# A change to a kernel

A Trainium2 kernel in Tile for eight cores. Each change is traced through the code before it is run; then its result is given, and at the end why.

## The inputs

From the reference program:

~~~python
D_MODEL = 2048
BATCH = 1
SEQ = 256
DEPTH = 1
MIX_WIDTH = D_MODEL
RWKV_HEAD_DIM = 64
RWKV_WIDTH = MIX_WIDTH // 2
RWKV_HEADS = RWKV_WIDTH // RWKV_HEAD_DIM
DECAY_LORA = 64
AAA_LORA = 64
GATE_LORA = 160
DIFF_HEAD_DIM = 64
DIFF_V_DIM = 2 * DIFF_HEAD_DIM
DIFF_WIDTH = MIX_WIDTH // 2
DIFF_HEADS = DIFF_WIDTH // DIFF_V_DIM
DIFF_QK_WIDTH = 2 * DIFF_HEADS * DIFF_HEAD_DIM
Q_BLOCK = 128
ROPE_THETA = 10000.0
D_FF = ((8 * D_MODEL // 3 + 255) // 256) * 256
N_BRANCHES = 2
NORM_EPS = 1e-6
RWKV_GN_EPS = 64e-5
SUBLN_EPS = 1e-5
RWKV_SEG_SIZES = (RWKV_WIDTH, RWKV_WIDTH, RWKV_WIDTH, DECAY_LORA, DECAY_LORA, AAA_LORA, AAA_LORA, GATE_LORA)
RWKV_COLS = sum(RWKV_SEG_SIZES)
DIFF_COLS = 2 * DIFF_QK_WIDTH + DIFF_WIDTH
GATE_COLS = N_BRANCHES * D_MODEL
IN_COLS = RWKV_COLS + DIFF_COLS + GATE_COLS
kernel_name = 'hybrid_rwkv7_diffattn_macaron_encoder'
~~~

The reference program's inputs, by name, type and shape, before any split over the cores:

~~~text
x: bfloat16 [1, 256, 2048]
ffn1_pre_g: bfloat16 [1, 2048]
ffn1_w_gu: bfloat16 [1, 2048, 11264]
ffn1_w_down: bfloat16 [1, 5632, 2048]
ffn1_post_g: bfloat16 [1, 2048]
mix_pre_g: bfloat16 [1, 2048]
w_in: bfloat16 [1, 2048, 10656]
mu_prev: bfloat16 [1, 3488]
mu_next: bfloat16 [1, 3488]
w0: bfloat16 [1, 2, 1024]
w_up: bfloat16 [1, 2, 64, 1024]
a0: bfloat16 [1, 2, 1024]
a_up: bfloat16 [1, 2, 64, 1024]
g_up: bfloat16 [1, 160, 1024]
k_k: bfloat16 [1, 1024]
k_a: bfloat16 [1, 1024]
r_k: bfloat16 [1, 16, 64]
gn_w: bfloat16 [1, 1024]
gn_b: bfloat16 [1, 1024]
lambda_q1: bfloat16 [1, 64]
lambda_k1: bfloat16 [1, 64]
lambda_q2: bfloat16 [1, 64]
lambda_k2: bfloat16 [1, 64]
subln_g: bfloat16 [1, 128]
w_branch_a: bfloat16 [1, 1024, 2048]
w_branch_b: bfloat16 [1, 1024, 2048]
w_out: bfloat16 [1, 2048, 2048]
mix_post_g: bfloat16 [1, 2048]
ffn2_pre_g: bfloat16 [1, 2048]
ffn2_w_gu: bfloat16 [1, 2048, 11264]
ffn2_w_down: bfloat16 [1, 5632, 2048]
ffn2_post_g: bfloat16 [1, 2048]
~~~

## The kernel

This version passes the check below. Parts that the changes do not touch are left out, as marked.

~~~python
import math
import numpy as np
import ml_dtypes
import concourse.bass as bass
import concourse.tile as tile
from concourse import mybir
from concourse.expressions import smin
BF = mybir.dt.bfloat16
F32 = mybir.dt.float32
A = mybir.AluOpType
AF = mybir.ActivationFunctionType
G8 = [list(range(8))]
DFF = 5632
FC = 704
RW = 3488
TH = math.exp(-0.5)
def input_shard_spec():
    c8 = ("core_a", "core_b", "hbm")
    return {
        "ffn1_w_down": (None, c8, None),
        "ffn2_w_down": (None, c8, None),
        "w_out": (None, c8, None),
# ... lines 23 to 34 left out
    }
def _bf(a):
    return np.ascontiguousarray(a.astype(ml_dtypes.bfloat16))
def _consts():
    p = np.arange(128)
    ident = np.eye(128)
# ... lines 41 to 51 left out
    half = 32
# ... lines 53 to 61 left out
        same = hs[:, None] == ht[None, :]
# ... lines 63 to 67 left out
    for d in range(2):
        q = np.arange(128)
        ht, t = q // 64, q % 64
        same = hs[:, None] == ht[None, :]
        for l in range(6):
            b = 1 << l
            blk = (s[:, None] // (2 * b)) == (t[None, :] // (2 * b))
            so, to = (s[:, None] // b) % 2, (t[None, :] // b) % 2
            m = same & blk & ((so == 0) & (to == 1) if d == 0 else (so == 1) & (to == 0))
            lev.append(m.astype(np.float64))
    lev = np.concatenate(lev, 1)
    late = _bf(np.concatenate([hblk, cen, perm, cos, sin, smask, lev], 1))
    return early, late
K = 1024
SPAN = {
    "early": (544, 0, 14), "rowsA": (256, 0, 0), "rowsP": (256, 0, 0), "gp": (64, 0, 0), "gv": (384, 0, 14), "onesf": (512, 0, 0), "onesr": (512, 0, 4),
    "xt0": (4 * K, 0, 0), "xt1": (4 * K, 0, 0), "xo": (4 * K, 0, 1), "xg": (8 * K, 0, 0), "junk": (4 * K, 0, 0),
    "R1": (K, 0, 1), "hres0": (K, 0, 14), "hres1": (K, 0, 14), "hm1": (3 * K, 0, 12), "lnr": (K, 0, 0),
    "wgu1": (44 * K, 0, 1), "wdn1": (20 * K, 0, 1),
    "wl": (2 * K, 0, 3), "wkk": (4 * K, 0, 3), "wr": (4 * K, 0, 3), "wv": (4 * K, 0, 3),
    "wq2": (4 * K, 0, 4), "wk2": (4 * K, 0, 4), "wv2": (4 * K, 0, 4), "wga": (8 * K, 0, 8), "wgb": (8 * K, 0, 8),
    "wba": (4 * K, 0, 8), "wbb": (4 * K, 0, 8), "wo": (8 * K, 0, 9),
    "late": (6400, 0, 8), "rowsB": (256, 0, 3), "bv": (128, 0, 8), "wup": (512, 0, 4), "aup": (512, 0, 4),
    "gup": (K, 0, 8), "lamt": (512, 0, 3), "nlam": (32, 3, 8),
    "send0": (4 * K, 1, 2), "send1": (4 * K, 1, 2), "recv0": (4 * K, 2, 2), "recv1": (4 * K, 2, 2),
    "uall0": (4 * K, 2, 8), "uall1": (4 * K, 2, 8),
    "lsh": (K, 3, 3), "lmine": (512, 3, 3), "lo": (4 * K, 3, 8), "kS": (K, 3, 4), "rS": (K, 3, 7), "vS": (K, 3, 7),
    "alz": (2 * K, 0, 5), "bez": (2 * K, 0, 5), "kaz": (2 * K, 0, 5), "vz": (K, 0, 5),
    "ksq": (512, 3, 4), "kn": (K, 3, 4), "kkn": (K, 3, 4), "the": (2 * K, 3, 4), "thw": (K, 3, 4),
    "sg": (2 * K, 4, 4), "aa": (2 * K, 4, 4), "cs": (2 * K, 4, 4), "cm": (2 * K, 4, 4), "cx": (2 * K, 4, 4),
    "ea": (2 * K, 4, 4), "eb": (2 * K, 4, 4), "er": (2 * K, 4, 4), "kd": (2 * K, 4, 7), "bb": (2 * K, 4, 4),
    "dm": (32, 4, 7), "rho": (K, 4, 7), "bs": (K, 4, 7), "bsb": (512, 4, 7), "bon": (K, 4, 8),
    "alT": (2 * K, 5, 7), "beT": (2 * K, 5, 7), "kaT": (2 * K, 5, 7), "vT": (K, 5, 7), "sc": (6 * K, 5, 7),
    "NL1": (2 * K, 5, 6), "NL2": (2 * K, 5, 6), "NL3": (2 * K, 5, 6), "NL4": (2 * K, 5, 6), "NL5": (2 * K, 5, 6),
    "Pm0": (2 * K, 5, 7), "Pm1": (2 * K, 5, 7), "Tm0": (2 * K, 5, 7), "Tm1": (2 * K, 5, 7),
    "RA": (2 * K, 5, 7), "Uz": (2 * K, 7, 7), "Wz": (2 * K, 7, 7), "Qz": (K, 7, 7), "Ph": (K, 7, 7), "St": (1536, 7, 7),
    "sgg": (4 * K, 4, 8), "sgb": (2 * K, 4, 8), "gg": (K, 4, 8), "ob": (512, 7, 8), "osq": (512, 7, 8), "yt": (K, 7, 8),
    "ya": (512, 7, 8), "yaall": (4 * K, 8, 8), "yball": (4 * K, 4, 8),
    "rawq": (512, 3, 8), "rawk": (512, 3, 8), "rtq": (K, 3, 8), "rtk": (K, 3, 8), "ruq": (K, 3, 8), "ruk": (K, 3, 8),
    "ropeq": (512, 3, 8), "ropek": (512, 3, 8), "v2": (512, 3, 8), "v2T": (512, 3, 8), "amT": (K, 3, 8),
    "ysq": (512, 3, 8), "yb": (512, 3, 8), "gta": (2 * K, 3, 8), "gtb": (2 * K, 3, 8), "mT": (K, 8, 9),
    "wgu2": (44 * K, 6, 11), "wdn2": (20 * K, 8, 12),
    "sendm0": (4 * K, 9, 10), "sendm1": (4 * K, 9, 10), "recvm0": (4 * K, 10, 10), "recvm1": (4 * K, 10, 10),
    "uallm0": (4 * K, 10, 11), "uallm1": (4 * K, 10, 11),
    "wd5": (4 * K, 0, 12),
    "sendf0": (4 * K, 12, 13), "sendf1": (4 * K, 12, 13), "recvf0": (4 * K, 13, 13), "recvf1": (4 * K, 13, 13),
    "fa0": (4 * K, 13, 14), "fa1": (4 * K, 13, 14),
}
def _place(order):
    placed, off = [], {}
    for n in order:
        b, s, e = SPAN[n]
        b = (b + 31) // 32 * 32
        o = 0
        moved = True
        while moved:
            moved = False
            for po, pb, ps, pe in placed:
                if ps <= e and s <= pe and po < o + b and o < po + pb:
                    o = po + pb
                    moved = True
        placed.append((o, b, s, e))
        off[n] = o
    return off, max(p[0] + p[1] for p in placed)
def _pack():
    rng = np.random.default_rng(0)
    names = sorted(SPAN, key=lambda n: (-SPAN[n][0], SPAN[n][1]))
    best = _place(names)
    rank = {n: i for i, n in enumerate(names)}
    for _ in range(60):
        r2 = {n: rank[n] + rng.normal() * 8 for n in names}
        cand = _place(sorted(names, key=lambda n: r2[n]))
        if cand[1] < best[1]:
            best, rank = cand, r2
    return best
def kernel(tc, ins, outs):
    nc = tc.nc
    V, S, T, GP, SY = nc.vector, nc.scalar, nc.tensor, nc.gpsimd, nc.sync
# ... lines 146 to 149 left out
    pid = SY.partition_id()
    offs, _ = _pack()
    with tc.sbuf_pool(name="per", bufs=1) as per, tc.sbuf_pool(name="wk", bufs=2) as wk, tc.psum_pool(
        name="ps", bufs=8
    ) as pp:
        def bank(dtype=F32):
            n = 512 if dtype == F32 else 1024
            return pp.tile([128, n], dtype, name="bk", tag="bk")
        def tl(shape, dtype, name, at=None):
            return per.tile(shape, dtype, name=name, offset=offs[at or name])
        def wt(shape, dtype, tag, bufs=None):
            kw = {} if bufs is None else {"bufs": bufs}
            return wk.tile(shape, dtype, name=tag, tag=tag, **kw)
        S.preload_act_table_set("natural_log_exp_and_others")
        chain = []
        def wload(o, i):
            ins_ = SY.dma_start(out=o, in_=i)
            if len(chain) >= 4:
                tc.add_manual_dep(
                    ins_.ins,
                    chain[-4].ins.name,
                    mybir.DependencyInfo(mybir.DependencyClass.Sync, mybir.DependencyReason.DATA),
                    reason="load pacing",
                )
            chain.append(ins_)
            return ins_
# ... lines 176 to 180 left out
        S.dma_start(out=early[:], in_=early_d[:])
# ... lines 182 to 184 left out
        S.dma_start(out=rowsP[:], in_=ins["ffn1_pre_g"][0].rearrange("(c p) -> c p", p=128))
        GP.memset(rowsA[0:16, :], 0.0)
        for i, n in enumerate(["", "ffn1_post_g", "mix_pre_g", "mix_post_g", "ffn2_pre_g", "ffn2_post_g"]):
# ... lines 188 to 191 left out
            )
        def load_gu(nm, tname, after=None):
            w = ins[nm][0]
            wt_ = tl([128, 16, 1408], BF, tname)
# ... lines 196 to 215 left out
        GP.memset(wd5[64:128, :], 0.0)
        def load_dn(nm, tname, after=None):
            w = ins[nm][0]
            wd = tl([128, 5, 2048], BF, tname)
            for k in range(5):
                i_ = wload(wd[:, k, :], w[k * 128 : (k + 1) * 128, :])
                if after is not None and k == 0:
                    hold(i_, after)
            wload(wd5[0:64, :], w[640:704, :])
            return [wd[:, k, :] for k in range(5)] + [wd5[:]]
        def hold(i_, after):
            tc.add_manual_dep(
                i_.ins,
                after.ins.name,
                mybir.DependencyInfo(mybir.DependencyClass.Sync, mybir.DependencyReason.DATA),
                reason="load held back",
            )
        wgu1 = load_gu("ffn1_w_gu", "wgu1")
        wdn1 = load_dn("ffn1_w_down", "wdn1")
        xo = tl([32, 2048], BF, "xo")
        for h in range(2):
            wload(xo[h * 16 : (h + 1) * 16, :], x2[bass.ds(pid * 16 + h * 128, 16), :])
        win = ins["w_in"][0]
        def wcols(tag, start, n):
            w_ = tl([128, 16, n], BF, tag)
            for k in range(0, 16, 8):
                wload(
                    w_[:, k : k + 8, :],
                    win[k * 128 : (k + 8) * 128, bass.ds(start, n)].rearrange("(k p) c -> p k c", p=128),
                )
            return w_
        lstart = smin(pid * 64, pid * 32 + 128)
        wl = wcols("wl", lstart + 3072, 64)
        wkk = wcols("wkk", pid * 128 + 1024, 128)
        wr = wcols("wr", pid * 128, 128)
        wv = wcols("wv", pid * 128 + 2048, 128)
        wq2 = wcols("wq2", pid * 128 + RW, 128)
        wk2 = wcols("wk2", pid * 128 + RW + 1024, 128)
        wv2 = wcols("wv2", pid * 128 + RW + 2048, 128)
        wga = wcols("wga", pid * 256 + RW + 3072, 256)
        wgb = wcols("wgb", pid * 256 + RW + 3072 + 2048, 256)
        wba = tl([128, 8, 256], BF, "wba")
        wbb = tl([128, 8, 256], BF, "wbb")
        wload(wbb[:], ins["w_branch_b"][0].rearrange("(k p) c -> p k c", p=128))
        wload(wba[:], ins["w_branch_a"][0].rearrange("(k p) c -> p k c", p=128))
        wo = tl([128, 2, 2048], BF, "wo")
        for k in range(2):
            wload(wo[:, k, :], ins["w_out"][0][k * 128 : (k + 1) * 128, :])
        late = tl([128, late_np.shape[1]], BF, "late")
        GP.dma_start(out=late[:], in_=late_d[:])
        hblk, cen, perm = late[:, 0:128], late[:, 128:256], late[:, 256:384]
        cos, sin = late[:, 384:640], late[:, 640:896]
        smask = [late[:, 896 + d * 384 : 896 + (d + 1) * 384] for d in range(2)]
        def lmask(d, l):
            o = 896 + 768 + (d * 6 + l) * 128
            return late[:, o : o + 128]
        pidg = pid
        rowsB = tl([18, 128], BF, "rowsB")
        GP.memset(rowsB[:], 0.0)
        mup, mun = ins["mu_prev"], ins["mu_next"]
        for i, m in enumerate([mup, mun]):
            SY.dma_start(
                out=rowsB[3 * i : 3 * i + 3, :],
                in_=m[0, 0:3072].rearrange("(s c) -> s c", c=1024)[:, bass.ds(pid * 128, 128)],
            )
            SY.dma_start(out=rowsB[16 + i : 17 + i, 0:64], in_=m[:, bass.ds(lstart + 3072, 64)])
        GP.dma_start(out=rowsB[6:8, :], in_=ins["w0"][0])
        GP.dma_start(out=rowsB[8:10, :], in_=ins["a0"][0])
        for i, n in enumerate(["k_k", "k_a"]):
            GP.dma_start(out=rowsB[10 + i : 11 + i, :], in_=ins[n][:, :])
# ... lines 286 to 310 left out
        V.tensor_copy(gv[:], pva[:, 0:96])
        def gb(i, n):
            return gv[:, i * 16 : (i + 1) * 16].unsqueeze(2).to_broadcast([128, 16, n])
        xg = tl([128, 16, 256], BF, "xg")
# ... lines 315 to 337 left out
        lnr = tl([128, 256], F32, "lnr")
        S.activation(lnr[:], pr1[:, 0:256], AF.Ln, bias=1e-6, scale=1.0 / 2048)
        S.activation(R1[:], lnr[:], AF.Exp, scale=-0.5)
        def glu_tile(hm, slot, n, gps, ups, R, rem=False):
            P = 64 if rem else 128
            e = wt([128, n], F32, "g_e")
            if R is not None:
                t = wt([128, n], F32, "g_t")
                V.tensor_tensor(t[0:P, :], gps, R[0:P, :], A.mult)
                src = t[0:P, :]
            else:
                src = gps
            S.activation(e[0:P, :], src, AF.Exp, scale=-1.0)
            S.activation(e[0:P, :], e[0:P, :], AF.Ln, bias=1.0)
            S.activation(e[0:P, :], e[0:P, :], AF.Exp, scale=-1.0)
            s_ = wt([128, n], F32, "g_s")
            V.tensor_tensor(s_[0:P, :], src, e[0:P, :], A.mult)
            if R is not None:
                GP.tensor_tensor(s_[0:P, :], s_[0:P, :], R[0:P, :], A.mult)
            V.tensor_tensor(hm[0:P, slot, :], ups, s_[0:P, :], A.mult)
        def down(hm, off, wd, send):
            for n in range(4):
                pb = bank()
                for k in range(6):
                    T.matmul(
                        pb[:],
                        hm[:, k, off : off + 128],
                        wd[k][:, n * 512 : (n + 1) * 512],
                        start=(k == 0),
                        stop=(k == 5),
                    )
                if n % 2 == 0:
                    S.copy(send[:, n * 512 : (n + 1) * 512], pb[:])
                else:
                    V.tensor_copy(send[:, n * 512 : (n + 1) * 512], pb[:])
        def a2a(dst, src):
            with tc.collective(replica_groups=G8, shared_outs=[dst], sems=1) as cc:
                inc = cc.remote_dma_broadcast_einops(dst, src, remote_sem=cc.sems[0], rearrange="R (S p) f -> S (R p) f")
                cc.wait_inc(cc.sems[0], inc, acquire=[dst])
        def ag(dst, src):
            with tc.collective(replica_groups=G8, shared_outs=[dst], sems=1) as cc:
                inc = cc.remote_dma_broadcast_einops(dst, src, remote_sem=cc.sems[0], repeat="R p f -> S p R f")
                cc.wait_inc(cc.sems[0], inc, acquire=[dst])
        def rstd_from(ps, n, lnscale, eps, add):
            l_ = wt([128, n], F32, f"ln{n}")
            S.activation(l_[:], ps, AF.Ln, bias=eps, scale=lnscale)
            r_ = wt([128, n], F32, f"rs{n}")
            S.activation(r_[:], l_[:], AF.Exp, scale=-0.5, bias=add)
            return r_
        def colsum16(sq):
            pb = bank()
            for c in range(16):
                T.matmul(pb[:, 0:16], ones, sq[:, c, :], start=(c == 0), stop=(c == 15))
            return pb
        def boundary(h, recv, gpost, gpre, add):
            pb = bank()
            for c in range(16):
                T.matmul(pb[:, c * 16 : (c + 1) * 16], recv[:, c * 128 : (c + 1) * 128], e16, start=True, stop=True)
            f = pb[:, 0:256].rearrange("p (c t) -> p c t", t=16)
            sq = wt([128, 16, 16], BF, "b_sq")
            S.activation(sq[:], f, AF.Square)
            t1 = wt([128, 16, 16], F32, "b_t1")
            V.tensor_tensor(t1[:], f, gb(gpost, 16), A.mult)
            pc = colsum16(sq)
            r_ = rstd_from(pc[:, 0:16], 16, 1.0 / 2048, 1e-6, add)
            V.tensor_tensor(t1[:], t1[:], r_[:].unsqueeze(1).to_broadcast([128, 16, 16]), A.mult)
            V.tensor_tensor(hres[h][:], hres[h][:], t1[:], A.add)
            if gpre is None:
                return None
            sq2 = wt([128, 16, 16], BF, "b_sq")
            S.activation(sq2[:], hres[h][:], AF.Square)
            t2 = wt([128, 16, 16], F32, "b_t2")
            V.tensor_tensor(t2[:], hres[h][:], gb(gpre, 16), A.mult)
            pc2 = colsum16(sq2)
            r2 = rstd_from(pc2[:, 0:16], 16, 1.0 / 2048, 1e-6, 0.0)
            u = wt([128, 16, 16], BF, "b_u")
            V.tensor_tensor(u[:], t2[:], r2[:].unsqueeze(1).to_broadcast([128, 16, 16]), A.mult)
            return u
        LNH = math.log(0.5)
        uall = [None, None]
        def run_boundary(sends, gpost, gpre, add, sfx):
            recvs = []
            for h in range(2):
                rv = tl([128, 2048], BF, f"recv{sfx}{h}")
                a2a(rv[:], sends[h][:])
                recvs.append(rv)
            for h in range(2):
                u = boundary(h, recvs[h], gpost, gpre, add)
                if u is not None:
                    ua = tl([128, 8, 256], BF, f"uall{sfx}{h}")
                    ag(ua[:], u[:].rearrange("p c t -> p (c t)"))
                    uall[h] = ua
        def urhs(h, c):
            return uall[h][:].rearrange("p r (c t) -> p r c t", t=16)[:, :, c, :]
        hm1 = tl([128, 6, 256], BF, "hm1")
        GP.memset(hm1[64:128, 5, :], 0.0)
        pbs = [bank() for _ in range(3)]
        for c in range(16):
# ... lines 436 to 444 left out
        for i in range(3):
            glu_tile(hm1, i, 256, pbs[i][:, 0:256], pbs[i][:, 256:512], R1)
        for i in range(3, 5):
            pb = bank()
            for g in range(2):
                for c in range(16):
                    o = g * 768 + i * 128
                    T.matmul(
                        pb[:, g * 256 : (g + 1) * 256], wgu1[:, c, o : o + 128], xg[:, c, :], start=(c == 0), stop=(c == 15)
                    )
            glu_tile(hm1, i, 256, pb[:, 0:256], pb[:, 256:512], R1)
        pb = bank()
        for c in range(16):
            T.matmul(pb[:, 0:256], wgu1[:, c, 640:768], xg[:, c, :], start=(c == 0), stop=(c == 15))
        glu_tile(hm1, 5, 256, pb[0:64, 0:256], pb[64:128, 0:256], R1, rem=True)
        hres = [tl([128, 16, 16], F32, f"hres{h}") for h in range(2)]
        pxo = bank(BF)
        for c in range(16):
            T.transpose(pxo[:, c * 32 : (c + 1) * 32], xo[:, c * 128 : (c + 1) * 128], ident[0:32, 0:32])
        for h in range(2):
            V.tensor_copy(
                hres[h][:], pxo[:, 0:512].rearrange("p (c t) -> p c t", t=32)[:, :, h * 16 : (h + 1) * 16]
            )
        sends = []
        for h in range(2):
            sd = tl([128, 2048], BF, f"send{h}")
            down(hm1, h * 128, wdn1, sd)
            sends.append(sd)
        run_boundary(sends, 1, 2, LNH, "")
        pvb = bank(BF)
        T.transpose(pvb[:, 0:18], rowsB[:], ident[0:18, 0:18])
        bv = tl([128, 32], F32, "bv")
        V.tensor_copy(bv[:, 0:18], pvb[:, 0:18])
        V.tensor_tensor(bv[:, 18:21], bv[:, 0:3], bv[:, 3:6], A.add)
        V.tensor_tensor(bv[:, 21:22], bv[:, 16:17], bv[:, 17:18], A.add)
        V.tensor_scalar(bv[:, 18:22], bv[:, 18:22], -1.0, 1.0, A.mult, A.add)
        V.tensor_scalar(bv[:, 22:27], bv[:, 6:11], -1.0, None, A.mult)
        V.tensor_scalar(bv[:, 27:28], bv[:, 11:12], -1.0, 1.0, A.mult, A.add)
        V.tensor_scalar(bv[:, 28:29], bv[:, 15:16], 0.8, None, A.mult)
        def col(i, P=128):
            return bv[0:P, i : i + 1]
        lp = wt([128, 2, 64], F32, "lp", 1)
        V.tensor_tensor(lp[:], lamt[:, 0:4:2, :], lamt[:, 1:4:2, :], A.mult)
        ls = wt([128, 2], F32, "ls", 1)
        V.tensor_reduce(ls[:], lp[:], mybir.AxisListType.X, A.add)
        le = wt([128, 2], F32, "le", 1)
        S.activation(le[:], ls[:], AF.Exp)
        nlam = tl([128, 1], F32, "nlam")
        V.scalar_tensor_tensor(nlam[:], le[:, 1:2], -0.2, le[:, 0:1], A.add, A.subtract)
        def proj(w_, n, out_ps):
            for h in range(2):
                for c in range(16):
                    T.matmul(
                        out_ps[:, h * 128 : (h + 1) * 128], w_[:, c, :] if n is None else w_[:, c, n * 128 : (n + 1) * 128],
                        urhs(h, c), start=(c == 0), stop=(c == 15),
                    )
        def shift(ps, P, ci, pi, ni, name, bf_out=None):
            t = tl([P, 256], F32, name)
            S.activation(t[:], ps, AF.Copy, scale=col(ci, P))
            V.scalar_tensor_tensor(t[:, 1:256], ps[:, 0:255], col(pi, P), t[:, 1:256], A.mult, A.add)
            if bf_out is None:
                V.scalar_tensor_tensor(t[:, 0:255], ps[:, 1:256], col(ni, P), t[:, 0:255], A.mult, A.add)
            else:
                V.scalar_tensor_tensor(bf_out[:, 0:255], ps[:, 1:256], col(ni, P), t[:, 0:255], A.mult, A.add)
                V.tensor_copy(bf_out[:, 255:256], t[:, 255:256])
            return t
        pl = bank()
        proj(wl, None, pl[0:64, 0:256])
        lmine = tl([64, 256], BF, "lmine")
        shift(pl[0:64, 0:256], 64, 21, 16, 17, "lsh", lmine)
        lo = tl([64, 8, 256], BF, "lo")
        ag(lo[:], lmine[:])
        pk = bank()
        proj(wkk, None, pk[:, 0:256])
        kS = shift(pk[:, 0:256], 128, 19, 1, 4, "kS")
        pr = bank()
        proj(wr, None, pr[:, 0:256])
        rS = shift(pr[:, 0:256], 128, 18, 0, 3, "rS")
        pv = bank()
        proj(wv, None, pv[:, 0:256])
        vS = shift(pv[:, 0:256], 128, 20, 2, 5, "vS")
        rawq, rawk, v2 = tl([128, 256], BF, "rawq"), tl([128, 256], BF, "rawk"), tl([128, 256], BF, "v2")
        for w_, raw in ((wq2, rawq), (wk2, rawk), (wv2, v2)):
            pq = bank()
            proj(w_, None, pq[:, 0:256])
            S.copy(raw[:], pq[:, 0:256])
        def bdt(name, n):
            t = tl([128, n, 128], BF, name)
            GP.memset(t[0:64, :, 64:128], 0.0)
            GP.memset(t[64:128, :, 0:64], 0.0)
            return t
        alz, bez, kaz = bdt("alz", 8), bdt("bez", 8), bdt("kaz", 8)
        vz = bdt("vz", 4)
        def bd_write(fn, dst):
            for hh in range(2):
                sl = slice(hh * 64, hh * 64 + 64)
                fn(sl, dst[sl, :, hh * 64 : hh * 64 + 64])
        bd_write(lambda sl, o: V.tensor_copy(o, vS[sl, :].rearrange("p (c t) -> p c t", t=64)), vz)
        ksq = tl([128, 256], BF, "ksq")
        S.activation(ksq[:], kS[:], AF.Square, scale=col(10))
        pn = bank()
        T.matmul(pn[:, 0:256], hblk, ksq[:], start=True, stop=True)
        kn = tl([128, 256], F32, "kn")
        V.tensor_scalar(kn[:], pn[:, 0:256], 1e-24, None, A.max)
        S.activation(kn[:], kn[:], AF.Ln, scale=2.0**20)
        S.activation(kn[:], kn[:], AF.Exp, scale=-0.5, bias=10 * math.log(2.0))
        kkn = tl([128, 256], F32, "kkn")
        V.scalar_tensor_tensor(kkn[:], kS[:], col(26), kn[:], A.mult, A.mult)
        the = tl([64, 512], F32, "the")
        lof = lo[:].rearrange("p r t -> p (r t)")
        S.activation(the[:], lof[:, 0:512], AF.Exp, scale=-2.0)
        S.activation(the[:], the[:], AF.Ln, bias=1.0)
        S.activation(the[:], the[:], AF.Exp, scale=-1.0)
        thw = tl([64, 512], BF, "thw")
        V.tensor_scalar(thw[:], the[:], 2.0, -1.0, A.mult, A.add)
        pz, pa = bank(), bank()
        sg = tl([128, 2, 256], F32, "sg")
# ... lines 562 to 564 left out
        for d in range(2):
            T.matmul(pa[:, d * 256 : (d + 1) * 256], aup[:, d, :], lo[:, 2 + d, :], start=True, stop=True)
        for d in range(2):
            S.activation(sg[:, d, :], pz[:, d * 256 : (d + 1) * 256], AF.Exp, scale=-1.0, bias=col(22 + d))
            S.activation(aa[:, d, :], pa[:, d * 256 : (d + 1) * 256], AF.Exp, scale=-1.0, bias=col(24 + d))
        for t in (sg, aa):
            S.activation(t[:], t[:], AF.Ln, bias=1.0)
            S.activation(t[:], t[:], AF.Exp, scale=-1.0)
        cs = tl([128, 2, 256], F32, "cs")
        for d in range(2):
# ... lines 575 to 626 left out
        for src, dst, n in ((vz, vT, 4), (alz, alT, 8), (bez, beT, 8), (kaz, kaT, 8)):
# ... lines 628 to 641 left out
        NL = [None] + [tl([128, 8, 128], BF, f"NL{l}") for l in range(1, 6)]
# ... lines 643 to 655 left out
        for l in range(1, 6):
            Pn = tl([128, 8, 128], BF, f"Pm{l}", f"Pm{l % 2}")
            Tn = tl([128, 8, 128], BF, f"Tm{l}", f"Tm{l % 2}") if l < 5 else None
            for g in range(2):
# ... lines 660 to 664 left out
                Y = wt([128, 4, 128], BF, f"Y{g}", 1)
# ... lines 666 to 682 left out
        RA = tl([128, 8, 128], BF, "RA")
# ... lines 684 to 691 left out
        for src, dst in ((RA, Uz), (alT, Wz)):
# ... lines 693 to 756 left out
        wdn2 = load_dn("ffn2_w_down", "wdn2", after=S.copy(ob[:], po[:, 0:256]))
# ... lines 758 to 768 left out
        ya = tl([128, 256], BF, "ya")
        V.tensor_tensor(ya[:], yt[:], gg[:], A.mult)
        qk = []
        for nm, raw in (("q", rawq), ("k", rawk)):
# ... lines 773 to 787 left out
        for h in range(2):
# ... lines 789 to 806 left out
            am = wt([128, 256], BF, "am")
            V.scalar_tensor_tensor(am[:], pr_[:, 1, :], sm[:, 1:2], pr_[:, 0, :], A.mult, A.add)
            for kt in range(2):
                T.transpose(pam[:, kt * 256 + h * 128 : kt * 256 + (h + 1) * 128], am[:, kt * 128 : (kt + 1) * 128], ident)
# ... lines 811 to 817 left out
        pys = bank()
        T.matmul(pys[:, 0:256], ones, ysq[:], start=True, stop=True)
        ry = rstd_from(pys[:, 0:256], 256, 1.0 / 128, 1e-5, 0.0)
        yb = tl([128, 256], BF, "yb")
        V.scalar_tensor_tensor(yb[:], pyb[:, 0:256], col(28), ry[:], A.mult, A.mult)
        yball = tl([128, 8, 256], BF, "yball")
        ag(yball[:], yb[:])
        gts = []
        for nm, w_ in (("a", wga), ("b", wgb)):
            pgt = bank()
            for n in range(2):
                proj(w_, n, pgt[:, n * 256 : (n + 1) * 256])
            e = tl([128, 512], F32, f"gt{nm}")
            S.activation(e[:], pgt[:], AF.Exp, scale=-1.0)
            S.activation(e[:], e[:], AF.Ln, bias=1.0)
            S.activation(e[:], e[:], AF.Exp, scale=-1.0)
            gts.append(e)
        yaall = tl([128, 8, 256], BF, "yaall")
        ag(yaall[:], ya[:])
        mg = []
        for w_, y_, g_ in ((wbb, yball, gts[1]), (wba, yaall, gts[0])):
            pm_ = bank()
            for n in range(2):
                for r in range(8):
                    T.matmul(
                        pm_[:, n * 256 : (n + 1) * 256], w_[:, r, n * 128 : (n + 1) * 128], y_[:, r, :],
                        start=(r == 0), stop=(r == 7),
                    )
            V.tensor_tensor(g_[:], pm_[:], g_[:], A.mult)
            mg.append(g_)
        mT = tl([128, 2, 256], BF, "mT")
        V.tensor_tensor(mT[:].rearrange("p n t -> p (n t)"), mg[0][:], mg[1][:], A.add)
        sends = []
        for h in range(2):
            sd = tl([128, 2048], BF, f"sendm{h}")
            for n in range(4):
                pb = bank()
                for k in range(2):
                    T.matmul(
                        pb[:], mT[:, k, h * 128 : (h + 1) * 128], wo[:, k, n * 512 : (n + 1) * 512],
                        start=(k == 0), stop=(k == 1),
                    )
                if n % 2 == 0:
                    S.copy(sd[:, n * 512 : (n + 1) * 512], pb[:])
                else:
                    V.tensor_copy(sd[:, n * 512 : (n + 1) * 512], pb[:])
            sends.append(sd)
        run_boundary(sends, 3, 4, 0.0, "m")
        sends = []
        for h in range(2):
            hm = hm1[:, :, h * 128 : (h + 1) * 128]
            for i in range(5):
                pb = bank()
                for g in range(2):
                    for c in range(16):
                        o = g * 768 + i * 128
                        T.matmul(
                            pb[:, g * 128 : (g + 1) * 128], wgu2[:, c, o : o + 128], urhs(h, c), start=(c == 0), stop=(c == 15)
                        )
                glu_tile(hm, i, 128, pb[:, 0:128], pb[:, 128:256], None)
            pb = bank()
            for c in range(16):
                T.matmul(pb[:, 0:128], wgu2[:, c, 640:768], urhs(h, c), start=(c == 0), stop=(c == 15))
            glu_tile(hm, 5, 128, pb[0:64, 0:128], pb[64:128, 0:128], None, rem=True)
            sd = tl([128, 2048], BF, f"sendf{h}")
            down(hm, 0, wdn2, sd)
            sends.append(sd)
        run_boundary(sends, 5, None, LNH, "f")
        for h in range(2):
            hb = wt([128, 16, 16], BF, "hb")
            V.tensor_copy(hb[:], hres[h][:])
            pt = bank(BF)
            for j in range(2):
                hj = wt([128, 8, 16], BF, "hj")
                V.tensor_copy(hj[:], hb[:, j::2, :])
                T.transpose(pt[:, j * 128 : (j + 1) * 128], hj[:].rearrange("p c t -> p (c t)"), ident)
            fo = wt([128, 256], BF, "fo")
            V.tensor_copy(fo[:], pt[:, 0:256])
            fa = tl([128, 8, 256], BF, f"fa{h}")
            ag(fa[:], fo[:])
            for c in range(8):
                (SY if c % 2 else S).dma_start(
                    out=out[0, h * 128 : (h + 1) * 128, c * 256 : (c + 1) * 256].rearrange("(r t) f -> t r f", t=16),
                    in_=fa[c * 16 : (c + 1) * 16, :, :],
                )
~~~

## The check

Each version is built for the chip and then run in the instruction-level simulator with its race detector on. The run must end, and the outputs must be finite and agree with the reference within bounds. A version can fail by a data race, a semaphore race, a deadlock, NaN or inf, wrong values, a read of memory that it has not written, or a refusal by the build. The simulator fills memory that was never written with NaN and refuses most reads of bytes that still belong to an earlier tile. Tile gives a tile its slot at its first write; tiles of one tag take their slots in the order in which the code first writes them, while other ready work may be reordered; a deadlock over slots is found when the kernel is built. The race detector takes semaphore waits and drains, with what follows from them, as order. Queue order serves between TensorE's matmuls and transposes, except in the row-tile case below; on another engine it does not order a compute instruction's write after an earlier compute instruction's read, whatever the distance. It also counts as data races, when nothing orders them, two engines on one PSUM bank and 32-partition quadrant, reads included; two matmuls from different row tiles of one tiling mode into one bank and quadrant; and two Pool instructions in which different Q7 cores both read or both write the same 16 partitions, the cores being counted from each operand's start partition. A wait on an engine's compute instruction covers its earlier compute instructions. Most reads of SBUF or PSUM bytes last written under another tensor's name are refused, padding included.

## Change 1, to the kernel above

~~~diff
--- before.py
+++ after.py
@@ -236,31 +236,21 @@
         for h in range(2):
             wload(xo[h * 16 : (h + 1) * 16, :], x2[bass.ds(pid * 16 + h * 128, 16), :])
         win = ins["w_in"][0]
-        def wcols(tag, start, n):
+        def wcols(tag, start, n, after=None):
             w_ = tl([128, 16, n], BF, tag)
             for k in range(0, 16, 8):
-                wload(
+                i_ = wload(
                     w_[:, k : k + 8, :],
                     win[k * 128 : (k + 8) * 128, bass.ds(start, n)].rearrange("(k p) c -> p k c", p=128),
                 )
+                if after is not None and k == 0:
+                    hold(i_, after)
             return w_
         lstart = smin(pid * 64, pid * 32 + 128)
         wl = wcols("wl", lstart + 3072, 64)
         wkk = wcols("wkk", pid * 128 + 1024, 128)
         wr = wcols("wr", pid * 128, 128)
         wv = wcols("wv", pid * 128 + 2048, 128)
-        wq2 = wcols("wq2", pid * 128 + RW, 128)
-        wk2 = wcols("wk2", pid * 128 + RW + 1024, 128)
-        wv2 = wcols("wv2", pid * 128 + RW + 2048, 128)
-        wga = wcols("wga", pid * 256 + RW + 3072, 256)
-        wgb = wcols("wgb", pid * 256 + RW + 3072 + 2048, 256)
-        wba = tl([128, 8, 256], BF, "wba")
-        wbb = tl([128, 8, 256], BF, "wbb")
-        wload(wbb[:], ins["w_branch_b"][0].rearrange("(k p) c -> p k c", p=128))
-        wload(wba[:], ins["w_branch_a"][0].rearrange("(k p) c -> p k c", p=128))
-        wo = tl([128, 2, 2048], BF, "wo")
-        for k in range(2):
-            wload(wo[:, k, :], ins["w_out"][0][k * 128 : (k + 1) * 128, :])
         late = tl([128, late_np.shape[1]], BF, "late")
         GP.dma_start(out=late[:], in_=late_d[:])
         hblk, cen, perm = late[:, 0:128], late[:, 128:256], late[:, 256:384]
@@ -355,27 +345,32 @@
             if R is not None:
                 GP.tensor_tensor(s_[0:P, :], s_[0:P, :], R[0:P, :], A.mult)
             V.tensor_tensor(hm[0:P, slot, :], ups, s_[0:P, :], A.mult)
-        def down(hm, off, wd, send):
+        def down(hm, off, wd, send, nk=6):
             for n in range(4):
                 pb = bank()
-                for k in range(6):
+                for k in range(nk):
                     T.matmul(
                         pb[:],
                         hm[:, k, off : off + 128],
                         wd[k][:, n * 512 : (n + 1) * 512],
                         start=(k == 0),
-                        stop=(k == 5),
+                        stop=(k == nk - 1),
                     )
                 if n % 2 == 0:
                     S.copy(send[:, n * 512 : (n + 1) * 512], pb[:])
                 else:
                     V.tensor_copy(send[:, n * 512 : (n + 1) * 512], pb[:])
-        def a2a(dst, src):
-            with tc.collective(replica_groups=G8, shared_outs=[dst], sems=1) as cc:
+                yield
+        def run(g, n=100):
+            for _ in range(n):
+                if next(g, "end") == "end":
+                    return
+        def a2a(dst, src, stream):
+            with tc.collective(replica_groups=G8, shared_outs=[dst], sems=1, stream=stream) as cc:
                 inc = cc.remote_dma_broadcast_einops(dst, src, remote_sem=cc.sems[0], rearrange="R (S p) f -> S (R p) f")
                 cc.wait_inc(cc.sems[0], inc, acquire=[dst])
-        def ag(dst, src):
-            with tc.collective(replica_groups=G8, shared_outs=[dst], sems=1) as cc:
+        def ag(dst, src, stream):
+            with tc.collective(replica_groups=G8, shared_outs=[dst], sems=1, stream=stream) as cc:
                 inc = cc.remote_dma_broadcast_einops(dst, src, remote_sem=cc.sems[0], repeat="R p f -> S p R f")
                 cc.wait_inc(cc.sems[0], inc, acquire=[dst])
         def rstd_from(ps, n, lnscale, eps, add):
@@ -389,7 +384,7 @@
             for c in range(16):
                 T.matmul(pb[:, 0:16], ones, sq[:, c, :], start=(c == 0), stop=(c == 15))
             return pb
-        def boundary(h, recv, gpost, gpre, add):
+        def boundary(h, recv, gpost, gpre, add, res):
             pb = bank()
             for c in range(16):
                 T.matmul(pb[:, c * 16 : (c + 1) * 16], recv[:, c * 128 : (c + 1) * 128], e16, start=True, stop=True)
@@ -398,35 +393,48 @@
             S.activation(sq[:], f, AF.Square)
             t1 = wt([128, 16, 16], F32, "b_t1")
             V.tensor_tensor(t1[:], f, gb(gpost, 16), A.mult)
+            yield
             pc = colsum16(sq)
             r_ = rstd_from(pc[:, 0:16], 16, 1.0 / 2048, 1e-6, add)
             V.tensor_tensor(t1[:], t1[:], r_[:].unsqueeze(1).to_broadcast([128, 16, 16]), A.mult)
             V.tensor_tensor(hres[h][:], hres[h][:], t1[:], A.add)
             if gpre is None:
-                return None
+                return
             sq2 = wt([128, 16, 16], BF, "b_sq")
             S.activation(sq2[:], hres[h][:], AF.Square)
             t2 = wt([128, 16, 16], F32, "b_t2")
             V.tensor_tensor(t2[:], hres[h][:], gb(gpre, 16), A.mult)
+            yield
             pc2 = colsum16(sq2)
             r2 = rstd_from(pc2[:, 0:16], 16, 1.0 / 2048, 1e-6, 0.0)
             u = wt([128, 16, 16], BF, "b_u")
             V.tensor_tensor(u[:], t2[:], r2[:].unsqueeze(1).to_broadcast([128, 16, 16]), A.mult)
-            return u
+            res.append(u)
+            yield
         LNH = math.log(0.5)
         uall = [None, None]
-        def run_boundary(sends, gpost, gpre, add, sfx):
-            recvs = []
-            for h in range(2):
-                rv = tl([128, 2048], BF, f"recv{sfx}{h}")
-                a2a(rv[:], sends[h][:])
-                recvs.append(rv)
-            for h in range(2):
-                u = boundary(h, recvs[h], gpost, gpre, add)
-                if u is not None:
-                    ua = tl([128, 8, 256], BF, f"uall{sfx}{h}")
-                    ag(ua[:], u[:].rearrange("p c t -> p (c t)"))
-                    uall[h] = ua
+        def exchange(d0, d1, sends, gpost, gpre, add, sfx):
+            run(d0)
+            rv = [tl([128, 2048], BF, f"recv{sfx}{h}") for h in range(2)]
+            a2a(rv[0][:], sends[0][:], "h0")
+            res = [[], []]
+            b0 = boundary(0, rv[0], gpost, gpre, add, res[0])
+            run(d1, 2)
+            run(b0, 1)
+            run(d1, 1)
+            run(b0, 1)
+            run(d1)
+            a2a(rv[1][:], sends[1][:], "h1")
+            run(b0)
+            def gather(h):
+                ua = tl([128, 8, 256], BF, f"uall{sfx}{h}")
+                ag(ua[:], res[h][0][:].rearrange("p c t -> p (c t)"), f"h{h}")
+                uall[h] = ua
+            if gpre is not None:
+                gather(0)
+            run(boundary(1, rv[1], gpost, gpre, add, res[1]))
+            if gpre is not None:
+                gather(1)
         def urhs(h, c):
             return uall[h][:].rearrange("p r (c t) -> p r c t", t=16)[:, :, c, :]
         hm1 = tl([128, 6, 256], BF, "hm1")
@@ -465,12 +473,8 @@
             V.tensor_copy(
                 hres[h][:], pxo[:, 0:512].rearrange("p (c t) -> p c t", t=32)[:, :, h * 16 : (h + 1) * 16]
             )
-        sends = []
-        for h in range(2):
-            sd = tl([128, 2048], BF, f"send{h}")
-            down(hm1, h * 128, wdn1, sd)
-            sends.append(sd)
-        run_boundary(sends, 1, 2, LNH, "")
+        sends = [tl([128, 2048], BF, f"send{h}") for h in range(2)]
+        exchange(*[down(hm1, h * 128, wdn1, sends[h]) for h in range(2)], sends, 1, 2, LNH, "")
         pvb = bank(BF)
         T.transpose(pvb[:, 0:18], rowsB[:], ident[0:18, 0:18])
         bv = tl([128, 32], F32, "bv")
@@ -508,26 +512,42 @@
                 V.scalar_tensor_tensor(bf_out[:, 0:255], ps[:, 1:256], col(ni, P), t[:, 0:255], A.mult, A.add)
                 V.tensor_copy(bf_out[:, 255:256], t[:, 255:256])
             return t
-        pl = bank()
-        proj(wl, None, pl[0:64, 0:256])
+        plo, pkr, pvv, pqk = bank(), bank(), bank(), bank()
+        def half(w_, o, h):
+            for c in range(16):
+                T.matmul(o[:, h * 128 : (h + 1) * 128], w_[:, c, :], urhs(h, c), start=(c == 0), stop=(c == 15))
+        first = ((wl, plo[0:64, 0:256]), (wkk, pkr[:, 0:256]), (wr, pkr[:, 256:512]), (wv, pvv[:, 0:256]))
+        for w_, o in first:
+            half(w_, o, 0)
         lmine = tl([64, 256], BF, "lmine")
-        shift(pl[0:64, 0:256], 64, 21, 16, 17, "lsh", lmine)
+        half(*first[0], 1)
+        shift(plo[0:64, 0:256], 64, 21, 16, 17, "lsh", lmine)
         lo = tl([64, 8, 256], BF, "lo")
-        ag(lo[:], lmine[:])
-        pk = bank()
-        proj(wkk, None, pk[:, 0:256])
-        kS = shift(pk[:, 0:256], 128, 19, 1, 4, "kS")
-        pr = bank()
-        proj(wr, None, pr[:, 0:256])
-        rS = shift(pr[:, 0:256], 128, 18, 0, 3, "rS")
-        pv = bank()
-        proj(wv, None, pv[:, 0:256])
-        vS = shift(pv[:, 0:256], 128, 20, 2, 5, "vS")
+        ag(lo[:], lmine[:], "lo")
+        lof = lo[:].rearrange("p r t -> p (r t)")
+        the = tl([64, 512], F32, "the")
+        lo_in = S.activation(the[:], lof[:, 0:512], AF.Exp, scale=-2.0)
+        wq2 = wcols("wq2", pid * 128 + RW, 128, lo_in)
+        wk2 = wcols("wk2", pid * 128 + RW + 1024, 128)
+        wv2 = wcols("wv2", pid * 128 + RW + 2048, 128)
+        wga = wcols("wga", pid * 256 + RW + 3072, 256)
+        wgb = wcols("wgb", pid * 256 + RW + 3072 + 2048, 256)
+        wba = tl([128, 8, 256], BF, "wba")
+        wbb = tl([128, 8, 256], BF, "wbb")
+        wload(wbb[:], ins["w_branch_b"][0].rearrange("(k p) c -> p k c", p=128))
+        wload(wba[:], ins["w_branch_a"][0].rearrange("(k p) c -> p k c", p=128))
+        wo = tl([128, 2, 2048], BF, "wo")
+        for k in range(2):
+            wload(wo[:, k, :], ins["w_out"][0][k * 128 : (k + 1) * 128, :])
+        for w_, o in first[1:]:
+            half(w_, o, 1)
+        kS = shift(pkr[:, 0:256], 128, 19, 1, 4, "kS")
+        rS = shift(pkr[:, 256:512], 128, 18, 0, 3, "rS")
+        vS = shift(pvv[:, 0:256], 128, 20, 2, 5, "vS")
         rawq, rawk, v2 = tl([128, 256], BF, "rawq"), tl([128, 256], BF, "rawk"), tl([128, 256], BF, "v2")
-        for w_, raw in ((wq2, rawq), (wk2, rawk), (wv2, v2)):
-            pq = bank()
-            proj(w_, None, pq[:, 0:256])
-            S.copy(raw[:], pq[:, 0:256])
+        for w_, o, raw in ((wq2, pqk[:, 0:256], rawq), (wk2, pqk[:, 256:512], rawk), (wv2, pvv[:, 256:512], v2)):
+            proj(w_, None, o)
+            S.copy(raw[:], o)
         def bdt(name, n):
             t = tl([128, n, 128], BF, name)
             GP.memset(t[0:64, :, 64:128], 0.0)
@@ -550,9 +570,6 @@
         S.activation(kn[:], kn[:], AF.Exp, scale=-0.5, bias=10 * math.log(2.0))
         kkn = tl([128, 256], F32, "kkn")
         V.scalar_tensor_tensor(kkn[:], kS[:], col(26), kn[:], A.mult, A.mult)
-        the = tl([64, 512], F32, "the")
-        lof = lo[:].rearrange("p r t -> p (r t)")
-        S.activation(the[:], lof[:, 0:512], AF.Exp, scale=-2.0)
         S.activation(the[:], the[:], AF.Ln, bias=1.0)
         S.activation(the[:], the[:], AF.Exp, scale=-1.0)
         thw = tl([64, 512], BF, "thw")
@@ -821,7 +838,7 @@
         yb = tl([128, 256], BF, "yb")
         V.scalar_tensor_tensor(yb[:], pyb[:, 0:256], col(28), ry[:], A.mult, A.mult)
         yball = tl([128, 8, 256], BF, "yball")
-        ag(yball[:], yb[:])
+        ag(yball[:], yb[:], "yb")
         gts = []
         for nm, w_ in (("a", wga), ("b", wgb)):
             pgt = bank()
@@ -833,7 +850,7 @@
             S.activation(e[:], e[:], AF.Exp, scale=-1.0)
             gts.append(e)
         yaall = tl([128, 8, 256], BF, "yaall")
-        ag(yaall[:], ya[:])
+        ag(yaall[:], ya[:], "ya")
         mg = []
         for w_, y_, g_ in ((wbb, yball, gts[1]), (wba, yaall, gts[0])):
             pm_ = bank()
@@ -847,24 +864,11 @@
             mg.append(g_)
         mT = tl([128, 2, 256], BF, "mT")
         V.tensor_tensor(mT[:].rearrange("p n t -> p (n t)"), mg[0][:], mg[1][:], A.add)
-        sends = []
-        for h in range(2):
-            sd = tl([128, 2048], BF, f"sendm{h}")
-            for n in range(4):
-                pb = bank()
-                for k in range(2):
-                    T.matmul(
-                        pb[:], mT[:, k, h * 128 : (h + 1) * 128], wo[:, k, n * 512 : (n + 1) * 512],
-                        start=(k == 0), stop=(k == 1),
-                    )
-                if n % 2 == 0:
-                    S.copy(sd[:, n * 512 : (n + 1) * 512], pb[:])
-                else:
-                    V.tensor_copy(sd[:, n * 512 : (n + 1) * 512], pb[:])
-            sends.append(sd)
-        run_boundary(sends, 3, 4, 0.0, "m")
-        sends = []
-        for h in range(2):
+        sends = [tl([128, 2048], BF, f"sendm{h}") for h in range(2)]
+        exchange(
+            *[down(mT, h * 128, [wo[:, k, :] for k in range(2)], sends[h], 2) for h in range(2)], sends, 3, 4, 0.0, "m"
+        )
+        def ffn2(h, send):
             hm = hm1[:, :, h * 128 : (h + 1) * 128]
             for i in range(5):
                 pb = bank()
@@ -879,10 +883,9 @@
             for c in range(16):
                 T.matmul(pb[:, 0:128], wgu2[:, c, 640:768], urhs(h, c), start=(c == 0), stop=(c == 15))
             glu_tile(hm, 5, 128, pb[0:64, 0:128], pb[64:128, 0:128], None, rem=True)
-            sd = tl([128, 2048], BF, f"sendf{h}")
-            down(hm, 0, wdn2, sd)
-            sends.append(sd)
-        run_boundary(sends, 5, None, LNH, "f")
+            yield from down(hm, 0, wdn2, send)
+        sends = [tl([128, 2048], BF, f"sendf{h}") for h in range(2)]
+        exchange(*[ffn2(h, sends[h]) for h in range(2)], sends, 5, None, LNH, "f")
         for h in range(2):
             hb = wt([128, 16, 16], BF, "hb")
             V.tensor_copy(hb[:], hres[h][:])
@@ -894,7 +897,7 @@
             fo = wt([128, 256], BF, "fo")
             V.tensor_copy(fo[:], pt[:, 0:256])
             fa = tl([128, 8, 256], BF, f"fa{h}")
-            ag(fa[:], fo[:])
+            ag(fa[:], fo[:], f"h{h}")
             for c in range(8):
                 (SY if c % 2 else S).dma_start(
                     out=out[0, h * 128 : (h + 1) * 128, c * 256 : (c + 1) * 256].rearrange("(r t) f -> t r f", t=16),
~~~

### Trace

1. The diff in order.
 - `wcols` gains `after`, which holds its first load.
 - The loads of `wq2` through `wo` leave the head of the kernel.
 - `down` becomes a generator with `nk`, yielding after each of its 4 banks; `run` drives generators.
 - `a2a` and `ag` take `stream`.
 - `boundary` becomes a generator that returns `u` through `res`.
 - `exchange` replaces `run_boundary` and interleaves `d1` with `b0`.
 - The projections use shared banks `plo`, `pkr`, `pvv`, `pqk`; `the` and `lof` move up; the removed loads reappear after `lo_in`.
 - The mix and ffn2 sections call `exchange`. `SPAN` is unchanged.

2. Generator counts. `down` yields 4 times. `run(d1, 2)` does n=0,1, `run(d1, 1)` does n=2, and `run(d1)` does n=3 and ends. `boundary` yields after `t1`, after `t2`, and after `res.append(u)`. `run(b0, 1)` twice reaches `t2`, and the final `run(b0)` reaches the append before `gather(0)` reads `res[0][0]`. With `gpre is None` the second `next` returns "end", and a later `next` on the finished generator gives "end" again. For ffn2, the first `next` on `d1` runs all six glu tiles and down n=0. All four n are therefore emitted before `a2a(rv[1][:], sends[1][:], "h1")`. The send buffers are complete.

3. Operands of `down` with `nk=2`. `mT` is [128, 2, 256], and `hm[:, k, off : off + 128]` gives [128,128]. `wd[k]` is `wo[:, k, :]`, sliced by 512 columns. `stop=(k == nk - 1)` falls at k=1. The products match the removed loop.

4. Shared PSUM banks: can one group's start flag destroy another's sum in `pkr`? The order is: `wkk` h0 into columns 0:128 (c=0..15, closed), then `wr` h0 into 256:384 (closed), then later `wkk` h1 into 128:256 and `wr` h1 into 384:512. The Trainium skill's PSUM page says that first_mm clears the bits of the whole bank but not its data, so only a group still open is harmed. No group is open when another starts. `pvv` takes `wv` in 0:256 and later `wv2` in 256:512, with groups again closed in turn. The four tiles are 2 KiB each, so they hold at most four of eight slots. `plo` uses partitions 0:64 only, and its reader `shift` stays within `plo[0:64, 0:256]`.

5. Does TensorE writing `pvv[:, 256:512]` for `wv2` meet the ACT and DVE reads of `pvv[:, 0:256]` in `shift`? Both accesses are to the same tile, and Tile tracks dependencies by bank, so the pair is serialised. The same tracking covers `S.copy(raw[:], o)` on `pqk[:, 0:256]` against the `wk2` matmuls. No unguarded bank pair remains.

6. Held loads. `lo_in` is the first Exp of `the`, and it needs `lo`, which needs `lmine` from `plo`. `plo` needs `wl`, loaded earlier, and `uall`. Nothing leading to `lo_in` reads `wq2`, `wk2`, `wv2` or later weights. The chain entry four back from `wq2`'s first load belongs to `wr`, whose load does not depend on `lo_in`. The loads that follow in the chain wait on these. Those of ffn2 come later in the printed order (the wgu2 call itself is left out). No cycle forms. `the` (3,4) and `lo` (3,8) move within their spans. `wq2` and the others are now written in phase 3, inside spans starting at 0.

7. `SPAN` versus the interleaving. `recv0` is (2,2), but `a2a(rv[0][:], ...)` now comes before `d1`, which still reads `wdn1` (0,1). If `_pack` lays `recv0` over `wdn1`, the collective must await `wdn1`'s release after d1's n=3. The bank of `b0` is first written between d1's n=1 and n=2, and banks go in code order, so n=2 would await b0's bank, b0 would await `recv0`, and `recv0` would await n=3: a deadlock. The placement therefore decides.

8. Placement by the starting order (size descending, then start), first fit. `wgu1` is at 0-44K and `wgu2` (6,11) also at 0. `wdn1` is at 44-64K and `wdn2` (8,12) likewise. `xg` is at 64K, `wga` at 72K, `wgb` at 80K, `wo` at 88-96K. Then `send0` and `send1` (1,2) go to 64K and 68K, over `xg`. `recv0` and `recv1` (2,2) go to 0 and 4K, over `wgu1`, whose reads all precede `exchange`. `uall0` lands at or above 44K, possibly over `wdn1`, but `gather(0)` follows `run(d1)`, so the release comes first.

9. The same test for the other exchanges. In "m", `sendm` goes to 64K and 68K and `recvm0` (10,10) to 72K, over `wga` (0,8). d1 reads `wo` at 88K and `mT` (8,9), a 1 KiB item placed later into whatever gap is free in phases 8 and 9. In that order `recvm0` does not sit on `wo`; `mT` is placed after the 4K items, and 72-76K holds `wga` until phase 8, so `mT` is not put there. In "f", `sendf0` and `sendf1` are at 0 and 4K and `recvf0` (13,13) is at 8K, over `wgu2`. All wgu2 reads of `ffn2(1)` come before d1's n=0, hence before b0's bank, so the wait resolves. `wdn2` at 44K is not under `recvf0`. `wd5` (0,12) starts at 0 and is stacked above 64K, away from it.

10. `sendf0` over `wgu2`: its copies would wait until ffn2(1)'s wgu2 reads end. Four banks stay held by d0's down, and four serve the glu tiles, which free theirs by writing `hm1` columns 128:256. Progress is possible.

11. Limit of steps 8 and 9. `_pack` tries 60 perturbed orders and keeps one only if the total shrinks. The phase-0 items alone come to about 176 KiB, which bounds the gain, but a better order cannot be excluded by hand. A swapped order could put `wdn1` or `wdn2` lowest, under a recv buffer. This is the one open risk, and it would be a deadlock.

12. Streams. Halves use "h0" and "h1", and the others "lo", "yb", "ya". Each collective takes one semaphore with `sems=1` and has its own `wait_inc`, and every core emits the same order. The final gathers reuse "h0" and "h1" after the earlier ones. Likely no wait can be met by another collective's increment on the printed lines.

13. Weighing. The riskiest new access is the write of `recv0`, `recvm0` and `recvf0` while d1 still reads its weights. The line that closes it is `off[n] = o` from first fit, which in the starting order puts them over `wgu1`, `wga` and `wgu2`, all finished with in time. The forecast is a pass, with a deadlock over a perturbed placement as the main alternative.

Verdict before the run: it passes the check (chance of passing: 57 in 100).

### Result

The version deadlocked.

~~~text
concourse.bass_interp.DeadlockException: Deadlock detected!
Tile recvf0_2352 (needed by I-2354, InstRemoteDMABroadcastHostgenTriggerAnt from kernel.py::369) is waiting for a slot of tag 'offset=4096 bytes=4096 bufs=1 align_bytes=32' of pool 'per' (bufs=1); live tiles on the bytes of that tag's free slots: wdn2_1612.
Tile recvf1_2353 (needed by I-2658, InstRemoteDMABroadcastHostgenTriggerAnt from kernel.py::369) is waiting for a slot of tag 'offset=16384 bytes=4096 bufs=1 align_bytes=32' of pool 'per' (bufs=1); live tiles on the bytes of that tag's free slots: wdn2_1612.
If tiles on the same bytes must be live at the same time, give one of them other bytes, for example with offset= or a larger ring window.
Core 0, ins I-2356, InstRemoteDMABroadcastHostgenTriggerAnt from kernel.py::370 deadlocked waiting for instruction I-2354, InstRemoteDMABroadcastHostgenTriggerAnt from kernel.py::369 to complete in instruction I-2356
Core 0, ins I-2357, InstRemoteWaitInc from kernel.py::371 deadlocked waiting for instruction I-2356, InstRemoteDMABroadcastHostgenTriggerAnt from kernel.py::370 to complete in instruction I-2357
Core 0, ins I-2357, InstRemoteWaitInc from kernel.py::371 deadlocked waiting for instruction I-2354, InstRemoteDMABroadcastHostgenTriggerAnt from kernel.py::369 to start in instruction I-2357
Core 0, ins I-2599, InstMatmult from kernel.py::390 deadlocked waiting for instruction I-2357, InstRemoteWaitInc from kernel.py::371 to complete in instruction I-2599
Core 0, ins I-2600, InstMatmult from kernel.py::390 deadlocked waiting for instruction I-2357, InstRemoteWaitInc from kernel.py::371 to complete in instruction I-2600
Core 0, ins I-2600, InstMatmult from kernel.py::390 deadlocked waiting for instruction I-2599, InstMatmult from kernel.py::390 to start in instruction I-2600
Core 0, ins I-2601, InstMatmult from kernel.py::390 deadlocked waiting for instruction I-2599, InstMatmult from kernel.py::390 to start in instruction I-2601
Core 0, ins I-2602, I
~~~

## Trying a fix

Step 11 found it, with step 7's cycle: recvf0 at offset 4096 lies on live wdn2 (8,12), and the matmuls of line 390 await its a2a. Starting each half-0 receive span in d1's phase supplies the conflict; recv0 and recvm0 need it too. recvf1 follows d1.

~~~diff
--- before.py
+++ after.py
@@ -90,5 +90,5 @@
     "late": (6400, 0, 8), "rowsB": (256, 0, 3), "bv": (128, 0, 8), "wup": (512, 0, 4), "aup": (512, 0, 4),
     "gup": (K, 0, 8), "lamt": (512, 0, 3), "nlam": (32, 3, 8),
-    "send0": (4 * K, 1, 2), "send1": (4 * K, 1, 2), "recv0": (4 * K, 2, 2), "recv1": (4 * K, 2, 2),
+    "send0": (4 * K, 1, 2), "send1": (4 * K, 1, 2), "recv0": (4 * K, 1, 2), "recv1": (4 * K, 2, 2),
     "uall0": (4 * K, 2, 8), "uall1": (4 * K, 2, 8),
     "lsh": (K, 3, 3), "lmine": (512, 3, 3), "lo": (4 * K, 3, 8), "kS": (K, 3, 4), "rS": (K, 3, 7), "vS": (K, 3, 7),
@@ -108,8 +108,8 @@
     "ysq": (512, 3, 8), "yb": (512, 3, 8), "gta": (2 * K, 3, 8), "gtb": (2 * K, 3, 8), "mT": (K, 8, 9),
     "wgu2": (44 * K, 6, 11), "wdn2": (20 * K, 8, 12),
-    "sendm0": (4 * K, 9, 10), "sendm1": (4 * K, 9, 10), "recvm0": (4 * K, 10, 10), "recvm1": (4 * K, 10, 10),
+    "sendm0": (4 * K, 9, 10), "sendm1": (4 * K, 9, 10), "recvm0": (4 * K, 9, 10), "recvm1": (4 * K, 10, 10),
     "uallm0": (4 * K, 10, 11), "uallm1": (4 * K, 10, 11),
     "wd5": (4 * K, 0, 12),
-    "sendf0": (4 * K, 12, 13), "sendf1": (4 * K, 12, 13), "recvf0": (4 * K, 13, 13), "recvf1": (4 * K, 13, 13),
+    "sendf0": (4 * K, 12, 13), "sendf1": (4 * K, 12, 13), "recvf0": (4 * K, 12, 13), "recvf1": (4 * K, 13, 13),
     "fa0": (4 * K, 13, 14), "fa1": (4 * K, 13, 14),
 }
~~~

No order tried by _pack can now put a half-0 receive buffer over wdn1, wo, mT or wdn2, so b0 no longer waits for the end of d1. Tiles that end a phase earlier are last read before b0's first bank. The starting order of names is unchanged, and phases 1, 9 and 12 have 4 KiB to spare below the peak of phase 0. A worse packing total, or a race in the streams that the deadlock hid, remains possible. Chance of passing: 77 in 100.

The patched version passed the check.

The run confirms that the deadlock is gone and that the changed packing still builds and passes; it was not run on a chip. The patch cures the fault: receive buffer and weights get separate bytes. It keeps the interleaving and gives up only byte sharing by the half-0 receive buffers in phases 1, 9 and 12. That `recv0` and `recvm0` needed their spans changed is not proven, since no run tested those edits alone.

## Why change 1 failed

The rule that decides comes from the code and the message: tiles placed on the same bytes cannot be live together, and `_place` separates only items for which `ps <= e and s <= pe`. Before the change `run_boundary` ran after both `down` calls, so the weights were finished with before any matmul read a receive buffer. For these weights and the receive buffers, disjoint phases then described the real order.

On a chip. The build stops while the instructions are being ordered, so no program exists and nothing reaches a chip.

The trace in hindsight. Step 7 found the mechanism, and step 11 stated the fault: a swapped order could put `wdn1` or `wdn2` "lowest, under a recv buffer". Steps 8 and 9 examined only the starting order, and step 13 took "`off[n] = o` from first fit" as closing the risk.

`_pack` returns the best of that order and 60 perturbed ones. The message's offsets 4096 and 16384 differ from step 9's 8K (and 12K by the same count) for the two buffers, so a perturbed order was used. Both ranges meet the one 20 KiB tile `wdn2`, so it starts below 8 KiB, against step 9's "`wdn2` at 44K is not under `recvf0`".

The phase numbers alone showed the danger without any placement, and the patched version changes only those. Step 10's `sendf0` over `wgu2` rests on the same unused order. Step 11's 176 KiB recounts correctly but excludes no order.

To carry over. When a change interleaves stages whose buffers are packed by hand-written lifetimes, compare each interval with the new emission order. If two tiles must now be live together but their intervals are disjoint, do not rely on one computed placement to keep them apart.
